# A change to a kernel

A Trainium2 kernel in Tile. Each change is traced through the code before it is run; then its result is given, and at the end why.

## The inputs

From the reference program:

~~~python
D_MODEL = 1024
BATCH = 1
SEQ = 128
DEPTH = 2
DEC_BATCH = 1
DEC_SEQ = 512
PAST_LEN = 256
GRID_W = 64
EPS = 1e-6
N_EVEN = (DEPTH + 1) // 2
N_ODD = DEPTH // 2
SSD_HEADS = 16
SSD_HEAD_DIM = 64
D_SSD = SSD_HEADS * SSD_HEAD_DIM
SSD_GROUPS = 2
SSD_STATE = 64
SSD_CONV_W = 4
SSD_CHUNK = 128
SSD_CONV_CH = D_SSD + 2 * SSD_GROUPS * SSD_STATE
ATT_HEADS = 8
ATT_HALF_DIM = 64
ATT_V_DIM = 2 * ATT_HALF_DIM
D_ATT = ATT_HEADS * ATT_V_DIM
Q_BLOCK = 128
ROPE_THETA = 10000.0
AXIS_ROT_DIM = ATT_HALF_DIM // 2
D_RNN = 1024
RNN_BLOCKS = 16
RNN_BLOCK_W = D_RNN // RNN_BLOCKS
RNN_CONV_W = 4
RG_C = 8.0
D_FF = 2816
FFN_CONV_W = 3
D_IN_EVEN = D_SSD + SSD_CONV_CH + 2 * SSD_HEADS + 3 * D_ATT
D_IN_ODD = 2 * D_RNN
kernel_name = 'hybrid_ssd_diffattn_rglru_dit_step'
~~~

The reference program's inputs, by name, type and shape:

~~~text
x_prompt: float32 [1, 128, 1024]
x_sample: float32 [1, 512, 1024]
c: float32 [1, 1024]
cache_attn_k: float32 [1, 1, 256, 8, 2, 64]
cache_attn_v: float32 [1, 1, 256, 8, 128]
state_ssd_fwd: float32 [1, 1, 16, 64, 64]
state_ssd_bwd: float32 [1, 1, 16, 64, 64]
state_lru_fwd: float32 [1, 1, 1024]
state_lru_bwd: float32 [1, 1, 1024]
c_ctx: float32 [1024]
w_mod: float32 [2, 1024, 6144]
b_mod: float32 [2, 6144]
norm_mix_g: float32 [2, 1024]
norm_ffn_g: float32 [2, 1024]
ssd_attn_w_in: float32 [1, 1024, 5408]
ssd_conv_w: float32 [1, 4, 1280]
ssd_conv_b: float32 [1, 1280]
ssd_a_log: float32 [1, 2, 16]
ssd_dt_bias: float32 [1, 2, 16]
ssd_d: float32 [1, 16]
ssd_norm_g: float32 [1, 1024]
diff_lambda: float32 [1, 4, 64]
diff_norm_g: float32 [1, 128]
ssd_attn_w_out: float32 [1, 2048, 1024]
lru_w_in: float32 [1, 1024, 2048]
lru_conv_w: float32 [1, 4, 1024]
lru_conv_b: float32 [1, 1024]
lru_wa: float32 [1, 2, 16, 64, 64]
lru_ba: float32 [1, 2, 1024]
lru_wx: float32 [1, 2, 16, 64, 64]
lru_bx: float32 [1, 2, 1024]
lru_lambda: float32 [1, 2, 1024]
lru_w_out: float32 [1, 1024, 1024]
ffn_w_up: float32 [2, 1024, 5632]
ffn_conv_w: float32 [2, 3, 5632]
ffn_conv_b: float32 [2, 5632]
ffn_w_down: float32 [2, 2816, 1024]
final_norm_g: float32 [1024]
~~~

## The kernel

This version passes the check below. Parts that the changes do not touch are left out, as marked.

~~~python
import heapq
import math
from contextlib import ExitStack
import concourse.bass as bass
import concourse.tile as tile
from concourse import mybir
from concourse._compat import with_exitstack
F32 = mybir.dt.float32
F32R = mybir.dt.float32r
AF = mybir.ActivationFunctionType
OP = mybir.AluOpType
AX = mybir.AxisListType.X
D = 1024
KD = D // 128
NP = 128
NS = 512
GAP = 2
S0 = NP + GAP
NT = S0 + NS
HALF = 322
OFF = 512 - HALF
EPS = 1e-6
D_FF = 2816
NF = D_FF // 128
HEADS = 8
PAST = 256
SWAP16 = list(range(16, 32)) + list(range(16))
CHUNKS = [(0, NP)] + [(S0 + 128 * i, S0 + 128 * (i + 1)) for i in range(NS // 128)]
STREAMS = ((0, slice(0, NP)), (1, slice(S0, NT)))
HALVES = ((0, HALF), (HALF, NT))
FF_CHUNKS = (5, 5, 4, 4, 4)
LRU = (9, 9, 23, 2, 10, 7, 9, 3)
class Core:
    pass
class Weights:
    def __init__(self, nc, pool, items):
        self.nc, self.pool, self.items = nc, pool, items
        self.loaded = self.parted = self.next = 0
        self.raw, self.parts = {}, {}
        self.n_raw, self.n_part = 3, 3
    def pump(self):
        while self.loaded < len(self.items) and self.loaded < self.parted + self.n_raw:
            ap, kt, w = self.items[self.loaded]
            t = self.pool.tile([128, 8, 128], F32, name="wraw", tag="wraw", bufs=self.n_raw)[:, :kt, :w]
            self.nc.sync.dma_start(t, ap.rearrange("(k p) c -> p k c", p=128))
            self.raw[self.loaded] = t
            self.loaded += 1
    def ahead(self):
        self.pump()
        while self.parted < len(self.items) and self.parted < self.next + self.n_part:
            ap, kt, w = self.items[self.parted]
            raw = self.raw.pop(self.parted)
            hi = self.pool.tile([128, 8, 128], F32R, name="whi", tag="whi", bufs=self.n_part)[:, :kt, :w]
            lo = self.pool.tile([128, 8, 128], F32R, name="wlo", tag="wlo", bufs=self.n_part)[:, :kt, :w]
            self.nc.scalar.copy(hi, raw)
            self.nc.gpsimd.tensor_sub(lo, raw, hi.bitcast(F32))
            self.parts[self.parted] = (hi, lo)
            self.parted += 1
            self.pump()
    def get(self):
        if self.next >= self.parted:
            self.ahead()
        p = self.parts.pop(self.next)
        self.next += 1
        return p
class Mods:
    def __init__(self, nc, pool, todo):
        self.nc, self.pool, self.todo = nc, pool, todo
        self.loaded = self.next = 0
        self.raw = {}
        self.n_first, self.first = 0, None
        self.late = None
    def pump(self):
        while self.loaded < len(self.todo):
            first = self.loaded < self.n_first
            if self.loaded >= (self.next + 16 if first else max(self.next, self.n_first) + 2):
                break
            ap = self.todo[self.loaded][0]
            w = ap.shape[-1]
            pool, n = (self.first, 16) if first else (self.pool, 2)
            t = pool.tile([128, w], F32, name="mraw", tag="mraw", bufs=n)
            self.nc.sync.dma_start(t, ap)
            self.raw[self.loaded] = t
            self.loaded += 1
    def flush(self):
        if self.late:
            f, self.late = self.late, None
            f()
    def step(self):
        self.flush()
        if self.next < len(self.todo):
            self.todo[self.next][1](self.raw.pop(self.next))
            self.next += 1
            self.pump()
@with_exitstack
def tile_hybrid_step(ctx: ExitStack, tc: tile.TileContext, a, o):
# ... lines 97 to 100 left out
    PSUM = bass.MemoryType.PSUM
    const = ctx.enter_context(tc.tile_pool(name="const", bufs=1))
    keep = ctx.enter_context(tc.tile_pool(name="keep", bufs=1))
    wpool = ctx.enter_context(tc.tile_pool(name="weights", bufs=1))
    dpool = ctx.enter_context(tc.tile_pool(name="scratch", bufs=1, space=bass.MemoryType.DRAM))
    ident = const.tile([128, 128], F32, name="ident")
    tri = const.tile([128, 2, 128], F32, name="tri")
    ones = const.tile([128, 128], F32, name="ones")
    zeros = const.tile([128, 32], F32, name="zeros")
    expo = const.tile([128, 8], F32, name="expo")
    X = keep.tile([128, KD, NT], F32, name="X")
    hhi = [keep.tile([128, NT], F32R, name=f"hhi{i}") for i in range(KD)]
    hlo = [keep.tile([128, NT], F32R, name=f"hlo{i}") for i in range(KD)]
    k.sq = keep.tile([128, NT], F32, name="sq")
    PAR = []
    def rows(name, ap, n):
        PAR.append((name, ap, n))
    def vec(ap):
        return ap.rearrange("(r c) -> r c", c=128)
    rows("b_mod0", vec(a["b_mod"][0]), 48)
    rows("g_mix0", vec(a["norm_mix_g"][0]), 8)
    rows("g_ffn0", vec(a["norm_ffn_g"][0]), 8)
    rows("ssd_cw", a["ssd_conv_w"][0].rearrange("k (t c) -> (k t) c", c=128), 40)
    rows("ssd_cb", vec(a["ssd_conv_b"][0]), 10)
    rows("ssd_g", vec(a["ssd_norm_g"][0]), 8)
    rows("diff_g", vec(a["diff_norm_g"][0]), 1)
    rows("ffn_cw0", a["ffn_conv_w"][0].rearrange("k (t c) -> (k t) c", c=128), 132)
    rows("ffn_cb0", vec(a["ffn_conv_b"][0]), 44)
    rows("b_mod1", vec(a["b_mod"][1]), 48)
    rows("g_mix1", vec(a["norm_mix_g"][1]), 8)
    rows("g_ffn1", vec(a["norm_ffn_g"][1]), 8)
    rows("lru_cw", a["lru_conv_w"][0].rearrange("k (t c) -> (k t) c", c=128), 32)
    rows("lru_cb", vec(a["lru_conv_b"][0]), 8)
    rows("lru_ba", a["lru_ba"][0].rearrange("d (t c) -> (d t) c", c=128), 16)
    rows("lru_bx", a["lru_bx"][0].rearrange("d (t c) -> (d t) c", c=128), 16)
# ... lines 136 to 138 left out
    rows("ffn_cw1", a["ffn_conv_w"][1].rearrange("k (t c) -> (k t) c", c=128), 132)
    rows("ffn_cb1", vec(a["ffn_conv_b"][1]), 44)
    rows("g_fin", vec(a["final_norm_g"]), 8)
    total = sum(n for _, _, n in PAR)
    nblk = (total + 127) // 128
    PC = const.tile([128, nblk * 128], F32, name="PC")
    pcol = {}
    def par(name, i=0, n=1):
        return PC[:, pcol[name] + i:pcol[name] + i + n]
    nc.scalar.dma_start(ident, a["k_const"][:, 0:128])
    nc.vector.memset(ones, 1.0)
    nc.vector.memset(zeros, 0.0)
    nc.gpsimd.memset(expo, -0.5)
    nc.vector.memset(X[:, :, NP:S0], 0.0)
    for t in hhi + hlo:
        nc.scalar.copy(t[:, NP:S0], zeros[:, :GAP])
    modc = [const.tile([128, 2, 48], F32, name=f"modc{l}") for l in range(2)]
    acol = [[const.tile([128, 2, KD], F32, name=f"acol{l}{w}") for w in range(2)] for l in range(2)]
    scp = const.tile([128, KD, 32], F32, name="scp")
    acc_pool = ctx.enter_context(tc.tile_pool(name="acc", bufs=1))
    def fma(out, in0, scalar, in1, op0=OP.mult, op1=OP.add, **kw):
        nc.vector.scalar_tensor_tensor(out, in0, scalar, in1, op0=op0, op1=op1, **kw)
    def make_mod(l, part, kt, half=None):
        j0, nj = (0, 4) if half is None else (2 * half, 2)
        np_ = 32 * nj
        def run(raw):
            if half is None:
                m = small()
            elif kt == 0:
# ... lines 168 to 170 left out
            for j in range(nj):
                nc.tensor.matmul(m[32 * j:32 * j + 32, :256], scp[:, kt, :], raw[:, j * 256:(j + 1) * 256],
                                 start=half is None or kt == 0, stop=half is None or kt == KD - 1)
            if half is not None and kt < KD - 1:
                return
            if half is not None or kt == 0:
                k.macc = acc_pool.tile([128, 256], F32, name="macc", tag="macc", bufs=2)
                nc.vector.tensor_copy(k.macc[:np_], m[:np_, :256])
            else:
                nc.vector.tensor_add(k.macc, k.macc, m[:, :256])
            if kt == KD - 1:
                M.late = lambda acc=k.macc: finish(acc)
        def finish(acc):
            t2 = small()
            for t in range(2):
                nc.tensor.transpose(t2[:, np_ * t:np_ * t + np_], acc[:np_, 128 * t:128 * t + 128], ident[:np_, :np_])
            tv = t2[:, :2 * np_].rearrange("p (t j r) -> p j t r", t=2, j=nj)
            i0, n = 8 * part + 2 * j0, 2 * nj
# ... lines 189 to 192 left out
            if part in (1, 4):
                g = par(("g_mix" if part == 1 else "g_ffn") + str(l), 2 * j0, n)
                for s in range(2):
                    fma(acol[l][part // 4][:, s, 2 * j0:2 * j0 + n], modc[l][:, s, i0:i0 + n], 1.0, g,
                        op0=OP.add, op1=OP.mult)
        return run
    items = []
    def add_w(ap, r0, kt, c0, w=128):
        items.append((ap[r0:r0 + 128 * kt, c0:c0 + w], kt, w))
    def map_rows(l, part, kt, c0, w):
        return a["w_mod"][l, kt * 128:(kt + 1) * 128, part * 1024 + c0:part * 1024 + c0 + w]
    todo = [(map_rows(0, part, kt, 512 * half, 512), make_mod(0, part, kt, half))
            for half in range(2) for part in (1, 0) for kt in range(KD)]
    n_first = len(todo)
    todo += [(map_rows(l, part, kt, 0, 1024), make_mod(l, part, kt))
             for l in range(2) for part in range(6) if l or part > 1 for kt in range(KD)]
    mctx = ExitStack()
    M = Mods(nc, mctx.enter_context(tc.tile_pool(name="maps", bufs=1, side="right")), todo)
    M.n_first = n_first
# ... lines 212 to 220 left out
    for h in range(HEADS):
        for b in (2336, 3360, 4384):
            add_w(w_in, 0, 8, b + 128 * h)
    for half in range(2):
        for n in range(8):
            add_w(w_out, 1024 * half, 8, 128 * n)
    def early(c):
        return FF_CHUNKS[c] - 1 if 0 < c < len(FF_CHUNKS) - 1 else FF_CHUNKS[c]
# ... lines 229 to 235 left out
        def ups(c, j0, j1):
            for j in range(starts[c] + j0, starts[c] + j1):
                add_w(up, 0, 8, 128 * j)
                add_w(up, 0, 8, D_FF + 128 * j)
        def downs(c):
            for n in range(8):
                add_w(dn, 128 * starts[c], FF_CHUNKS[c], 128 * n)
# ... lines 243 to 257 left out
    W = Weights(nc, wpool, items)
    k.bg, k.events, k.clock, k.count = [], [], 0, 0
    def after(n, f):
        heapq.heappush(k.events, (k.clock + n, k.count, f))
        k.count += 1
    def tick(n=1):
        k.clock += n
        while k.events and k.events[0][0] <= k.clock:
            heapq.heappop(k.events)[2]()
        for e in list(k.bg):
            e[1] -= n
            while e[1] <= 0:
                try:
                    e[1] += next(e[0])
                except StopIteration:
                    k.bg.remove(e)
                    break
    def spawn(gen):
        e = [gen, 0]
        k.bg.append(e)
        return e
    def until(cond):
        while not cond():
            assert k.bg or k.events
            tick(1)
    def drain(*es):
        until(lambda: not any(e in k.bg for e in es))
    def mm3(ps, w, x, c0, c1, p0, start, stop):
        (whi, wlo), (xhi, xlo) = w, x
        nc.tensor.matmul(ps[:whi.shape[-1], p0:p0 + c1 - c0], whi, xhi[:, c0:c1], start=start, stop=False)
        nc.tensor.matmul(ps[:whi.shape[-1], p0:p0 + c1 - c0], whi, xlo[:, c0:c1], start=False, stop=False)
        nc.tensor.matmul(ps[:whi.shape[-1], p0:p0 + c1 - c0], wlo, xhi[:, c0:c1], start=False, stop=stop)
    def wk(w, kt):
        return w[0][:, kt], w[1][:, kt]
    def wide():
        return k.psum.tile([128, 1024], F32, name="wide", tag=k.wide_tag, bufs=k.wide_bufs)
# ... lines 294 to 297 left out
        for _ in range(n):
# ... lines 299 to 308 left out
    H = list(zip(hhi, hlo))
    def split_into(pair, src, n0=0, n1=NT, lo_eng=None):
        hi, lo = pair
        nc.scalar.copy(hi[:, n0:n1], src)
        (lo_eng or nc.vector).tensor_sub(lo[:, n0:n1], src, hi[:, n0:n1].bitcast(F32))
    def conv(pool, ps, cw, cb, ntaps, t, nt, tag, bufs):
        out = pool.tile([128, NT], F32, name=tag, tag=tag, bufs=bufs)
        conv_into(out, ps, cw, cb, ntaps, t, nt)
        return out
    def conv_into(out, ps, cw, cb, ntaps, t, nt):
        left = ntaps // 2
        nc.scalar.activation(out, ps, AF.Identity, scale=par(cw, left * nt + t), bias=par(cb, t))
        for j in range(ntaps):
            s = j - left
            if s < 0:
                fma(out[:, -s:], ps[:, :NT + s], par(cw, j * nt + t), out[:, -s:])
            elif s > 0:
                fma(out[:, :NT - s], ps[:, s:], par(cw, j * nt + t), out[:, :NT - s])
    def square_acc(src, first):
        if first:
            nc.scalar.activation(k.sq, src, AF.Square)
        else:
            t = k.tmp.tile([128, NT], F32, name="sqt", tag=k.sq_tag, bufs=k.n_sqt)
            nc.scalar.activation(t, src, AF.Square)
            nc.vector.tensor_add(k.sq, k.sq, t)
    def mtile(tag=None):
        if tag is None:
            tag = k.m_tags.pop(0)
            k.m_tags.append(tag)
        return k.psum.tile([128, 512], F32, name="mt", tag=tag, bufs=1)
    def small():
        return mtile("m" if k.narrow else None)
    def rstd_cols():
        m = mtile()
        for c, (c0, c1) in enumerate(CHUNKS):
            nc.tensor.matmul(m[:, 16 * c:16 * c + 16], k.sq[:, c0:c1], ones[:, :16], start=True, stop=True)
        v = acc_pool.tile([128, 5], F32, name="msq", tag="msq", bufs=2)
        nc.vector.tensor_scalar(v, m[:, 0:80:16], 1.0 / D, EPS, op0=OP.mult, op1=OP.add)
        r = acc_pool.tile([128, 5], F32, name="rstd", tag="rstd", bufs=2)
        nc.gpsimd.tensor_tensor(r, v, expo[:, :5], op=OP.pow)
        return r
    def rstd_rows():
        r = rstd_cols()
        if k.wide_tag == "s":
            w = wide()
            rs, rp = w[:, 512:], w[:, :512]
        else:
            rs, rp = mtile(), mtile()
        for c in range(5):
            out = rp[:, :128] if c == 0 else rs[:, 128 * (c - 1):128 * c]
            nc.tensor.matmul(out, r[:, c:c + 1].to_broadcast([128, 128]), ident, start=True, stop=True)
        return rp[:, :128], rs
    def normed(src, A, B):
        rr = rstd_rows()
        ts = {}
        def low(kt):
            t = ts.pop(kt)
            if kt % 2 or not B:
                (nc.gpsimd if kt % 2 else nc.vector).tensor_sub(hlo[kt], t, hhi[kt].bitcast(F32))
                return
            for s, cols in STREAMS:
                fma(hlo[kt][:, cols], t[:, cols], B(s, kt), hhi[kt][:, cols].bitcast(F32), op0=OP.add, op1=OP.subtract)
        for kt in range(KD):
            t = ts[kt] = k.tmp.tile([128, NT], F32, name="sqt", tag=k.sq_tag, bufs=k.n_sqt)
            if kt % 2 or not B:
                nc.gpsimd.memset(t[:, NP:S0], 0.0)
            for s, cols in STREAMS:
                fma(t[:, cols], rr[s], A(s, kt), src[:, kt, cols], op0=OP.mult, op1=OP.mult)
                if B and kt % 2:
                    nc.scalar.activation(t[:, cols], t[:, cols], AF.Identity, bias=B(s, kt))
# ... lines 379 to 382 left out
            if kt:
                low(kt - 1)
        low(KD - 1)
    def modulated(l, which):
        normed(X, lambda s, kt: acol[l][which][:, s, kt:kt + 1],
               lambda s, kt: modc[l][:, s, 24 * which + kt:24 * which + kt + 1])
    def add_gated(ps, n, l, part):
        for s, cols in STREAMS:
            fma(X[:, n, cols], ps[:, cols], modc[l][:, s, 8 * part + n:8 * part + n + 1], X[:, n, cols])
    k.n_sqt, k.sq_tag = 3, "sqt"
    def psum_plan(pool, narrow):
        k.psum = pool
        k.m_tags = ["m", "o"]
        k.narrow = narrow
        k.wide_tag, k.wide_bufs = ("s", 2) if narrow else ("g", 3)
    sctx = ExitStack()
    def small_loads():
        pool = sctx.enter_context(tc.tile_pool(name="state", bufs=1, side="right"))
        dtb = pool.tile([128, 32], F32, name="dtb")
        nega = pool.tile([128, 32], F32, name="nega")
        dcol = pool.tile([128, 8], F32, name="dcol")
        def bcast(ap, n):
            return bass.AP(tensor=ap.tensor, offset=ap.offset, ap=[[0, 128], [1, n]])
        nc.gpsimd.dma_start(dtb, bcast(a["ssd_dt_bias"], 32))
        nc.gpsimd.dma_start(nega, bcast(a["ssd_a_log"], 32))
        for s in range(2):
            d = a["ssd_d"]
            nc.gpsimd.dma_start(dcol[64 * s:64 * s + 64],
                                bass.AP(tensor=d.tensor, offset=d.offset + s, ap=[[0, 64], [2, 8]]))
        ends = []
        for d, nm in enumerate(("state_ssd_fwd", "state_ssd_bwd")):
            t = pool.tile([128, 4, 2, 64], F32, name=f"ends{d}")
            for g in range(2):
                nc.gpsimd.dma_start(t[:, :, g], a[nm][0, 0, 8 * g:8 * g + 8].rearrange("(j h) p n -> (h p) j n", j=4))
            ends.append(t)
        return dtb, nega, dcol, ends
    xd = dpool.tile([128, KD, NT], F32, name="xd")
    def start():
        with ExitStack() as st:
            pool = st.enter_context(tc.tile_pool(name="p0", bufs=1))
            M.first = pool
            crow = pool.tile([16, 128], F32, name="crow")
            nc.scalar.dma_start(crow[0:8], vec(a["c"][0]))
            nc.scalar.dma_start(crow[8:16], vec(a["c_ctx"]))
            xt = pool.tile([128, 5, D], F32, name="xt")
            for c in range(5):
                nc.sync.dma_start(xt[:, c], a["x_sample"][0, 128 * c - 128:128 * c] if c else a["x_prompt"][0])
            for _ in range(16):
                M.pump()
            prow = [pool.tile([128, 128], F32, name=f"prow{i}") for i in range(nblk)]
            if total % 128:
                nc.gpsimd.memset(prow[-1], 0.0)
            at = 0
            for name, ap, n in PAR:
                pcol[name] = at
                i = 0
                while i < n:
                    b, r = divmod(at + i, 128)
                    m = min(n - i, 128 - r)
                    nc.sync.dma_start(prow[b][r:r + m], ap[i:i + m])
                    i += m
                at += n
            W.pump()
            M.pump()
            def params(b):
                m = k.psum.tile([128, 512], F32, name="pp", tag="g", bufs=2)
                nc.tensor.transpose(m[:, :128], prow[b], ident)
                nc.vector.tensor_copy(PC[:, 128 * b:128 * b + 128], m[:, :128])
            m = mtile("m")
            nc.tensor.transpose(m[:, :16], crow, ident[:16, :16])
            th = pool.tile([128, 16], F32, name="th")
            nc.scalar.activation(th, m[:, :16], AF.Tanh, scale=0.5)
            s2 = pool.tile([128, 16], F32, name="s2")
            fma(s2, th, 1.0, m[:, :16], op0=OP.add, op1=OP.mult)
            nc.vector.memset(scp, 0.0)
            nc.vector.tensor_scalar(scp[:, :, 0:2], s2.rearrange("p (s k) -> p k s", s=2), 0.5, None, op0=OP.mult)
            xn = pool.tile([128, KD, NT], F32, name="xn")
            sums = pool.tile([128, 5], F32, name="sums")
            rs = pool.tile([128, 5], F32, name="rs")
            for c, (c0, c1) in enumerate(CHUNKS):
                junk = pool.tile([128, D], F32, name="junk", tag="junk", bufs=1)
                if c % 2:
                    fma(junk, xt[:, c], 1.0, xt[:, c], op0=OP.mult, op1=OP.mult, accum_out=sums[:, c:c + 1])
                else:
                    nc.scalar.activation(junk, xt[:, c], AF.Square, accum_out=sums[:, c:c + 1])
                g = wide()
                for kt in range(KD):
                    nc.tensor.transpose(g[:, 128 * kt:128 * kt + 128], xt[:, c, 128 * kt:128 * kt + 128], ident)
                nc.scalar.copy(X[:, :, c0:c1], g.rearrange("p (k t) -> p k t", k=KD))
                nc.vector.tensor_scalar(rs[:, c:c + 1], sums[:, c:c + 1], 1.0 / D, EPS, op0=OP.mult, op1=OP.add)
                nc.gpsimd.tensor_tensor(rs[:, c:c + 1], rs[:, c:c + 1], expo[:, :1], op=OP.pow)
                m = k.psum.tile([128, 512], F32, name="rr", tag="g", bufs=2)
                nc.tensor.matmul(m[:, :128], rs[:, c:c + 1].to_broadcast([128, 128]), ident, start=True, stop=True)
                nc.vector.tensor_mul(xn[:, :, c0:c1], X[:, :, c0:c1], m[:, None, :128].to_broadcast([128, KD, 128]))
            nc.gpsimd.dma_start(tri, a["k_const"][:, 128:384].rearrange("p (a b) -> p a b", a=2))
            k.given = small_loads()
            W.ahead()
            def scaled(kt):
                t = pool.tile([128, NT], F32, name="xs", tag="xs", bufs=2)
                nc.gpsimd.memset(t[:, NP:S0], 0.0)
                for s, cols in STREAMS:
                    A, B = acol[0][0][:, s, kt:kt + 1], modc[0][:, s, kt:kt + 1]
                    nc.scalar.activation(hhi[kt][:, cols], xn[:, kt, cols], AF.Identity, scale=A, bias=B)
                    nc.vector.tensor_scalar(t[:, cols], xn[:, kt, cols], A, B, op0=OP.mult, op1=OP.add)
                (nc.gpsimd if kt % 2 else nc.vector).tensor_sub(hlo[kt], t, hhi[kt].bitcast(F32))
            def blocks():
                params(0)
                for half in range(2):
                    for _ in range(16):
                        M.step()
                    M.flush()
                    for kt in range(4 * half, 4 * half + 4):
                        scaled(kt)
                    if half == 0:
                        nc.scalar.dma_start(xd, X)
                        for b in range(1, nblk):
                            params(b)
                    for kt in range(4 * half, 4 * half + 4):
                        yield H[kt]
            return gemm(blocks(), 2, KD)
    def softplus(pool, out, x, sign, n):
        t = pool.tile([128, 4, n], F32, name="sp", tag="xw", bufs=1)
        ax, e, z, p = [t[:, i] for i in range(4)]
        nc.scalar.activation(ax, x, AF.Abs)
        nc.scalar.activation(e, ax, AF.Exp, scale=-1.0)
        nc.vector.tensor_scalar(ax, e, 2.0, None, op0=OP.add)
        nc.vector.reciprocal(z, ax)
        nc.vector.tensor_mul(z, z, e)
        nc.vector.tensor_mul(ax, z, z)
        nc.vector.tensor_scalar(p, ax, 1.0 / 15, None, op0=OP.mult)
        for c in (13, 11, 9, 7, 5, 3):
            fma(p, p, 1.0 / c, ax, op0=OP.add, op1=OP.mult)
        fma(p, p, 1.0, z, op0=OP.add, op1=OP.mult)
        nc.vector.tensor_scalar(e, x, float(sign), 0.0, op0=OP.mult, op1=OP.max)
        fma(out, p, 2.0, e, op0=OP.mult, op1=OP.add)
    def half_unit(xs, evac):
        W.ahead()
        w = W.get()
        for c0, c1 in HALVES:
            ps = k.psum.tile([128, 512], F32, name="gh", tag="g", bufs=2)
            for kt, x in enumerate(xs):
                mm3(ps, wk(w, kt), x, c0, c1, 0, kt == 0, kt == len(xs) - 1)
                tick(1)
            evac(ps[:, :c1 - c0], c0, c1)
        M.step()
        W.ahead()
    lam_init = 0.8 - 0.6 * math.exp(0.0)
    def to_tokens(T, src, t):
        g = wide()
        for c, (c0, c1) in enumerate(CHUNKS):
            nc.tensor.transpose(g[:, 128 * c:128 * c + 128], src[:, c0:c1], ident)
        nc.scalar.copy(T[:, :, 128 * t:128 * t + 128], g[:, :640].rearrange("p (c f) -> p c f", c=5))
    def ssd(ctx2, ps):
        pool = k.tmp = ctx2.enter_context(tc.tile_pool(name="ssd", bufs=1))
        order = [0, 4, 1, 5, 2, 6, 3, 7]
        dtb, nega, dcol, ends = k.given
        nc.scalar.activation(nega, nega, AF.Exp)
        nc.vector.tensor_scalar(nega, nega, -1.0, None, op0=OP.mult)
        BT = conv(pool, ps[0], "ssd_cw", "ssd_cb", 4, 8, 10, "E", 4)
        CT = conv(pool, ps[1], "ssd_cw", "ssd_cb", 4, 9, 10, "CT", 1)
        nc.scalar.activation(BT, BT, AF.Silu)
        nc.scalar.activation(CT, CT, AF.Silu)
        dtT = pool.tile([32, NT], F32, name="dtT", tag="dtT")
        def dt_out(p, c0, c1):
            nc.scalar.copy(dtT[:, c0:c1], p[:32])
        half_unit(H, dt_out)
        dt = pool.tile([128, 160], F32, name="dt")
        acs = pool.tile([128, 160], F32, name="acs")
        wst = pool.tile([128, 160], F32, name="wst")
        cd = pool.tile([128, 5, 2, 8], F32, name="cd")
        Btok = pool.tile([128, 5, 128], F32, name="Btok")
        CBm = pool.tile([128, 5, 2, 2, 128], F32, name="CBm")
        acsT = pool.tile([32, 640], F32, name="acsT", tag="dtT")
        ad = dpool.tile([32, 640], F32, name="ad")
        xtk, zt, Ms, Cs = {}, {}, {}, {}
        k.y_done = 0
        def col(v, c, d, t, h):
            i = 32 * c + 16 * d + 2 * t + h
            return v[:, i:i + 1]
        def prep():
            m = mtile()
            for c, (c0, c1) in enumerate(CHUNKS):
                nc.tensor.transpose(m[:, 32 * c:32 * c + 32], dtT[:, c0:c1], ident[:32, :32])
            x = pool.tile([128, 160], F32, name="dA")
            nc.vector.tensor_add(x.rearrange("p (c h) -> p c h", c=5), m[:, :160].rearrange("p (c h) -> p c h", c=5),
                                 dtb[:, None, :].to_broadcast([128, 5, 32]))
            softplus(pool, dt, x, 1, 160)
            nc.vector.tensor_mul(x.rearrange("p (c h) -> p c h", c=5), dt.rearrange("p (c h) -> p c h", c=5),
                                 nega[:, None, :].to_broadcast([128, 5, 32]))
            yield 8
            m, m2 = mtile(), mtile()
            for c in range(5):
                for d in range(2):
                    q = slice(32 * c + 16 * d, 32 * c + 16 * d + 16)
                    nc.tensor.matmul(m[:, q], tri[:, d], x[:, q], start=True, stop=True)
            nc.tensor.matmul(m2[:, :160], ones, x, start=True, stop=True)
            nc.scalar.copy(acs, m[:, :160])
# ... lines 580 to 608 left out
        def heads(t, d, n, part, c0, nt):
            src = ad[16 * d + 2 * t:16 * d + 2 * t + 2, c0:]
            nc.sync.dma_start(part, bass.AP(tensor=src.tensor, offset=src.offset, ap=[[0, n], [640, 2], [1, nt]]))
        def mask_terms():
# ... lines 613 to 615 left out
            def load(t):
                es = []
                for d in range(2):
                    e = pool.tile([128, 2, 640], F32, name="E", tag="E", bufs=4)
                    heads(t, d, 128, e, 0, 640)
                    es.append(e)
                pend[t] = es
            load(order[0])
            for i, t in enumerate(order):
# ... lines 625 to 643 left out
                if i % 2 == 0:
# ... lines 645 to 647 left out
                    for d in range(2):
                        q = pool.tile([128, 2, 512], F32, name="Cs", tag="Cs", bufs=2)
# ... lines 650 to 657 left out
                mm = Ms[t] = pool.tile([128, 2, 640], F32, name="M", tag="M", bufs=2)
                nc.gpsimd.tensor_add(mm, es[0], es[1])
                yield 3
        def y_terms():
            for i in range(4):
# ... lines 663 to 665 left out
                S = [[None] * 5, [None] * 5]
                ms = []
                for d in range(2):
                    xw = pool.tile([128, 2, 5, 2, 64], F32, name="xw", tag="xw", bufs=1)
# ... lines 670 to 681 left out
                    fin = pool.tile([128, 128], F32, name="fin", tag="fin", bufs=2)
# ... lines 683 to 687 left out
                    s = S[d][cs[1]] = pool.tile([128, 128], F32, name="S", tag="S", bufs=12)
                    nc.vector.tensor_copy(s, m2[:, :128])
                    nc.scalar.copy(ends[d][:, i], m2[:, 128:256].rearrange("p (g n) -> p g n", g=2))
                    for n in range(1, 4):
                        c, c2 = cs[n], (cs[n] + 1 if d == 0 else cs[n] - 1)
                        s = S[d][c2] = pool.tile([128, 128], F32, name="S", tag="S", bufs=12)
# ... lines 694 to 731 left out
        def tokens(t):
            g = wide()
            for c, (c0, c1) in enumerate(CHUNKS):
                nc.tensor.transpose(g[:, 128 * c:128 * c + 128], X[:, t, c0:c1], ident)
            x = pool.tile([128, 5, 128], F32, name="xtk", tag="xtk", bufs=4)
            nc.scalar.copy(x, g[:, :640].rearrange("p (c f) -> p c f", c=5))
            xtk[t] = x
        for what, t in plan:
# ... lines 740 to 745 left out
            else:
                until(lambda: k.z_done >= n_z - 1)
                z = pool.tile([128, NT], F32, name="zt", tag="zt", bufs=2)
                def z_out(p, c0, c1):
                    nc.scalar.activation(z[:, c0:c1], p, AF.Silu)
# ... lines 751 to 764 left out
    def attention(ctx2, OT):
        pool = k.tmp = ctx2.enter_context(tc.tile_pool(name="att", bufs=1))
        k.n_sqt = 2
        k.m_tags = ["m"]
        rope = pool.tile([128, 2, NS], F32, name="rope")
        nc.sync.dma_start(rope, a["k_rope"].rearrange("p (a t) -> p a t", a=2))
        lp = pool.tile([128, 4, 64], F32, name="lp")
        d = a["diff_lambda"]
        nc.gpsimd.dma_start(lp, bass.AP(tensor=d.tensor, offset=d.offset, ap=[[0, 128], [64, 4], [1, 64]]))
        lv = pool.tile([128, 2], F32, name="lv")
        ls = pool.tile([128, 64], F32, name="ls")
# ... lines 776 to 778 left out
        nlam = pool.tile([128, 1], F32, name="nlam")
        nc.vector.tensor_sub(nlam, lv[:, 1:2], lv[:, 0:1])
        nc.vector.tensor_scalar(nlam, nlam, -lam_init, None, op0=OP.add)
        subg = pool.tile([128, 1], F32, name="subg")
        nc.vector.tensor_scalar(subg, par("diff_g"), 1.0 - lam_init, None, op0=OP.mult)
        def rope_split(f, nm):
            sw = pool.tile([128, NS], F32, name="sw", tag="sw", bufs=2)
            nc.vector.stream_shuffle(sw, f, SWAP16)
            nc.gpsimd.tensor_mul(sw, sw, rope[:, 1])
            nc.vector.tensor_mul(f, f, rope[:, 0])
            nc.vector.tensor_add(f, f, sw)
            hi = pool.tile([128, NS], F32R, name=nm + "hi", tag=nm + "hi", bufs=2)
            lo = pool.tile([128, NS], F32R, name=nm + "lo", tag=nm + "lo", bufs=2)
            split_into((hi, lo), f, 0, NS)
            return hi, lo
        def project(h):
            st = Core()
            pk = pool.tile([128, 2, 128], F32, name="pk", tag="pk", bufs=2)
            st.pv = pool.tile([128, 2, 128], F32, name="pv", tag="pv", bufs=2)
            nc.gpsimd.dma_start(pk, a["cache_attn_k"][0, 0, :, h].rearrange("(i p) c d -> p i (c d)", p=128))
            nc.gpsimd.dma_start(st.pv, a["cache_attn_v"][0, 0, :, h].rearrange("(i p) e -> p i e", p=128))
            for nm in "qk":
                f = pool.tile([128, NS], F32, name="f", tag="f", bufs=2)
                fp = pool.tile([128, NP], F32, name="fp" + nm, tag="fp" + nm, bufs=2)
                def out(p, c0, c1):
                    if c0 == 0:
                        nc.scalar.copy(fp, p[:, :NP])
                        nc.scalar.copy(f[:, :c1 - S0], p[:, S0:c1])
                    else:
                        nc.scalar.copy(f[:, c0 - S0:], p)
# ... lines 809 to 811 left out
                if nm == "k":
# ... lines 813 to 816 left out
                    hi = pool.tile([128, PAST], F32R, name="pkhi", tag="pkhi", bufs=2)
                    lo = pool.tile([128, PAST], F32R, name="pklo", tag="pklo", bufs=2)
                    split_into((hi, lo), m[:, :PAST], 0, PAST)
                    nk = pool.tile([128, 128], F32, name="nk", tag="nk", bufs=2)
# ... lines 821 to 823 left out
            f = pool.tile([128, NT], F32, name="vf", tag=k.sq_tag, bufs=k.n_sqt)
            def outv(p, c0, c1):
                nc.scalar.copy(f[:, c0:c1], p)
            half_unit(H, outv)
            st.v = pool.tile([128, 5, 128], F32, name="v", tag="v", bufs=2)
# ... lines 829 to 837 left out
        def softmax_part(s, p, mx, sm):
            nc.vector.reduce_max(mx, s, axis=AX)
            nc.vector.tensor_scalar(mx, mx, -0.125, None, op0=OP.mult)
            nc.scalar.activation(p, s, AF.Exp, bias=mx, scale=0.125, accum_out=sm)
        def soften(p, sm, n):
            r = pool.tile([128, 2], F32, name="rs", tag="rs", bufs=2)
            nc.vector.reciprocal(r, sm)
            nc.vector.tensor_mul(r[:, 1:2], r[:, 1:2], nlam)
            nc.vector.tensor_scalar(p[0][:, :n], p[0][:, :n], r[:, 0:1], None, op0=OP.mult)
            fma(p[0][:, :n], p[1][:, :n], r[:, 1:2], p[0][:, :n])
        def stats():
            return [pool.tile([128, 2], F32, name=n, tag=n, bufs=2) for n in ("mx", "sm")]
        def scores(u, c):
# ... lines 851 to 866 left out
            p = pool.tile([128, NS + PAST], F32, name="p", tag="p", bufs=4)
# ... lines 868 to 871 left out
        def flip(u):
            n = 6 if u[1] < 4 else 1
            s = wide()
            for i in range(n):
                nc.tensor.transpose(s[:, 128 * i:128 * i + 128], u[3][:, 128 * i:128 * i + 128], ident)
            pt = pool.tile([128, 6, 128], F32, name="pt", tag="pt", bufs=2)
            u.append(pt)
            ptf = pt.rearrange("p a b -> p (a b)")
            h = 64 * n
            nc.scalar.copy(ptf[:, :h], s[:, :h])
            nc.vector.tensor_copy(ptf[:, h:2 * h], s[:, h:2 * h])
        def values(u):
            st, j, pt = sts[u[0]], u[1], u[5]
            if j in (0, 4):
                st.o = k.psum.tile([128, 512], F32, name="oo", tag="o", bufs=1)
            if j == 4:
                nc.tensor.matmul(st.o[:, :128], pt[:, 0], st.v[:, 0], start=True, stop=True)
                return
            for i in range(6):
                v = st.v[:, 1 + i] if i < 4 else st.pv[:, i - 4]
                nc.tensor.matmul(st.o[:, 128 * j:128 * j + 128], pt[:, i], v, start=i == 0, stop=i == 5)
        def normalize(src, n):
            w = 128 * n
            sq = pool.tile([128, 512], F32, name="osq", tag="sw", bufs=2)
            v = pool.tile([128, 4], F32, name="ov", tag="ov", bufs=2)
            on = pool.tile([128, 512], F32, name="on", tag="on", bufs=1)
# ... lines 898 to 904 left out
            return on
        def place(on, n, dst):
            m = mtile()
            for j in range(n):
                nc.tensor.transpose(m[:, 128 * j:128 * j + 128], on[:, 128 * j:128 * j + 128], ident)
            nc.scalar.activation(dst, m[:, :128 * n], AF.Copy, scale=subg)
# ... lines 911 to 944 left out
        def residual(n, last):
            def out(p, c0, c1):
                for s, cols in STREAMS:
                    b0, b1 = max(c0, cols.start), min(c1, cols.stop)
                    if b0 < b1:
                        fma(X[:, n, b0:b1], p[:, b0 - c0:b1 - c0], modc[0][:, s, 16 + n:17 + n], X[:, n, b0:b1])
            half_unit(H, out)
            if last:
                square_acc(X[:, n], n == 0)
# ... lines 954 to 962 left out
    with ExitStack() as ev:
        psum_plan(ev.enter_context(tc.tile_pool(name="ps1", bufs=1, space=PSUM)), True)
# ... lines 965 to 967 left out
        evp = ev.enter_context(tc.tile_pool(name="ev", bufs=1))
        OT = evp.tile([128, KD, NT], F32, name="OT")
        with ExitStack() as c2:
            attention(c2, OT)
    def ffn(l, final=None):
        with ExitStack() as st:
            psum_plan(st.enter_context(tc.tile_pool(name=f"psf{l}", bufs=1, space=PSUM)), False)
            pool = k.tmp = st.enter_context(tc.tile_pool(name=f"ffn{l}", bufs=1))
            modulated(l, 1)
            hid, vals = {}, {}
            def up_out(j, gate, ps):
                c = conv(pool, ps, f"ffn_cw{l}", f"ffn_cb{l}", 3, j + NF * gate, 2 * NF, "gc" if gate else "vc", 2)
                if not gate:
                    vals[j] = c
                    return
                nc.scalar.activation(c, c, AF.Silu)
                nc.vector.tensor_mul(c, c, vals.pop(j))
                hi = pool.tile([128, NT], F32R, name="hidh", tag="hidh", bufs=9)
                lo = pool.tile([128, NT], F32R, name="hidl", tag="hidl", bufs=9)
                split_into((hi, lo), c)
                hid[j] = (hi, lo)
            ups = [(j, g) for c, n in enumerate(FF_CHUNKS) for j in range(ffn_starts[c], ffn_starts[c] + n)
                   for g in range(2)]
            def up(n):
                js = [ups.pop(0) for _ in range(n)]
                for (j, g), ps in zip(js, gemm(H, n)):
                    up_out(j, g, ps)
            def down(c, last):
                xs = [hid.pop(j) for j in range(ffn_starts[c], ffn_starts[c] + FF_CHUNKS[c])]
                for n in range(8):
                    ps = gemm(xs, 1)[0]
                    for s, cols in STREAMS:
                        fma(X[:, n, cols], ps[:, cols], modc[l][:, s, 40 + n:41 + n], X[:, n, cols])
                    if last:
                        square_acc(X[:, n], n == 0)
                        if final:
                            final(n)
# ... lines 1005 to 1017 left out
    def odd():
        with ExitStack() as st:
            psum_plan(st.enter_context(tc.tile_pool(name="psl", bufs=1, space=PSUM)), False)
            pool = k.tmp = st.enter_context(tc.tile_pool(name="lru", bufs=1))
            k.n_sqt, k.sq_tag = 4, "t0"
            bd = [pool.tile([128, 2, 2, 128], F32, name=f"bd{i}") for i in range(2)]
            for b in bd:
                nc.gpsimd.memset(b, 0.0)
            cols = pool.tile([128, 6, 2, 8], F32, name="lcols")
# ... lines 1027 to 1033 left out
            last = pool.tile([128, 2, 8], F32, name="last")
            def col(i, d, t):
                return cols[:, i, d, t:t + 1]
            def gates_in(t):
                b = bd[t % 2]
                for i, nm in enumerate(("lru_wa", "lru_wx")):
                    for s in range(2):
                        r = slice(64 * s, 64 * s + 64)
                        nc.sync.dma_start(b[r, :, i, r], a[nm][0, :, 2 * t + s].rearrange("d k j -> k d j"))
            def tmp(tag, bufs=1):
                return pool.tile([128, NT], F32, name=tag, tag=tag, bufs=bufs)
            gys = {}
            def recur(t, ps):
                xr = conv(pool, ps, "lru_cw", "lru_cb", 4, t, 8, "xr", 3)
                v = Core()
                def parts():
                    v.xp = (pool.tile([128, NT], F32R, name="xh", tag="xh", bufs=2),
                            pool.tile([128, NT], F32R, name="xl", tag="xl", bufs=2))
                    split_into(v.xp, xr)
                def blocks():
                    b = bd[t % 2]
                    v.bh = pool.tile([128, 2, 2, 128], F32R, name="bh", tag="bh", bufs=2)
                    v.bl = pool.tile([128, 2, 2, 128], F32R, name="bl", tag="bl", bufs=2)
                    nc.scalar.copy(v.bh, b)
                    nc.gpsimd.tensor_sub(v.bl, b, v.bh.bitcast(F32))
                    if t < 6:
                        gates_in(t + 2)
                hs = []
                def product(d, i):
                    if i == 0:
                        hs.append([])
                    w = tmp("t%d" % i, 4)
                    hs[d].append(w)
                    for c0, c1 in HALVES:
                        ps = mtile()
                        mm3(ps, (v.bh[:, d, i], v.bl[:, d, i]), v.xp, c0, c1, 0, True, True)
                        nc.scalar.activation(w[:, c0:c1], ps[:, :c1 - c0], AF.Tanh, scale=0.5,
                                             bias=col(hba if i == 0 else hbx, d, t))
                def decay(d):
                    t1 = hs[d][0]
                    inv, e = tmp("inv", 2), tmp("e", 4)
                    nc.scalar.activation(inv, t1, AF.Exp, scale=col(s4, d, t), bias=col(s4, d, t))
                    nc.scalar.activation(t1, t1, AF.Tanh, scale=col(s2, d, t), bias=col(s2, d, t))
                    hs[d] += [inv, e]
                def forms(d):
                    t1, t2, inv, e = hs[d]
                    fma(t2, t2, 1.0, xr, op0=OP.add, op1=OP.mult)
                    nc.vector.tensor_scalar(inv, inv, 0.5, 0.5, op0=OP.mult, op1=OP.add)
                    fma(e, t1, 1.0, inv, op0=OP.subtract, op1=OP.mult)
                    fma(inv, e, 2.0, inv, op0=OP.add, op1=OP.mult)
                    nc.gpsimd.tensor_mul(t2, t2, inv)
                    fma(e, t1, 1.0, inv, op0=OP.add, op1=OP.mult)
                def roots():
                    for t1, t2, inv, e in hs:
                        nc.scalar.activation(t1, t1, AF.Sqrt, scale=-1.0)
                    for t1, t2, inv, e in hs:
                        nc.gpsimd.tensor_mul(t2, t2, t1)
                        nc.gpsimd.memset(e[:, NP:S0], 0.0)
                        nc.gpsimd.memset(t2[:, NP:S0], 0.0)
                def scan(d):
                    t1, t2, inv, e = hs[d]
                    if d == 0:
                        nc.vector.tensor_copy(t2[:, S0 - 1:S0], par("h0", t))
                        nc.vector.tensor_tensor_scan(t1, e, t2, 0.0, op0=OP.mult, op1=OP.add)
                        nc.vector.tensor_copy(last[:, 0, t:t + 1], t1[:, NP - 1:NP])
                        return
                    nc.vector.tensor_tensor_scan(t1[:, ::-1], e[:, ::-1], t2[:, ::-1], par("h1", t),
                                                 op0=OP.mult, op1=OP.add)
                    nc.vector.tensor_copy(last[:, 1, t:t + 1], t1[:, 0:1])
                    nc.gpsimd.tensor_add(hs[0][0], hs[0][0], t1)
                def gated():
                    fma(gys[t], hs[0][0], 0.5, gys[t], op0=OP.mult, op1=OP.mult)
                    k.scanned = t + 1
# ... lines 1107 to 1119 left out
            def gelu(t, ps):
                g = gys[t] = tmp("gy", 8)
                nc.scalar.activation(g, ps, AF.Square)
                c = math.sqrt(2 / math.pi)
                nc.vector.tensor_scalar(g, g, c * 0.044715, c, op0=OP.mult, op1=OP.add)
                nc.vector.tensor_mul(g, g, ps)
                after(5, lambda: nc.scalar.activation(g, g, AF.Tanh))
                after(7, lambda: fma(g, g, 1.0, ps, op0=OP.add, op1=OP.mult))
# ... lines 1128 to 1149 left out
            lt = pool.tile([16, 128], F32, name="lt")
# ... lines 1151 to 1160 left out
    with ExitStack() as fin:
        fp = fin.enter_context(tc.tile_pool(name="fin", bufs=1, side="right"))
        yt = fp.tile([128, 5, D], F32, name="yt")
        wait = []
        def final(n):
# ... lines 1166 to 1178 left out
            xg = k.tmp.tile([128, NT], F32, name="xg", tag=k.sq_tag, bufs=k.n_sqt)
            nc.scalar.activation(xg, X[:, n], AF.Copy, scale=par("g_fin", n))
            wait.append((n, xg))
        ffn(1, final)
_INS = ["x_prompt", "x_sample", "c", "cache_attn_k", "cache_attn_v", "state_ssd_fwd", "state_ssd_bwd",
# ... lines 1184 to 1188 left out
_OUTS = [("y_prompt", (1, 128, 1024)), ("y_sample", (1, 512, 1024)), ("new_attn_k", (1, 1, 128, 8, 2, 64)),
# ... lines 1190 to 1205 left out
def kernel(**inputs):
# ... lines 1207 to 1213 left out
    given = {n: _np.ascontiguousarray(inputs[n]) for n in _INS}
    given.update(_tables())
    for name, x in given.items():
        arrays[f"in_{name}_dram"] = x
        args[name] = nc.dram_tensor(f"in_{name}_dram", x.shape, _mybir.dt.from_np(x.dtype), kind="ExternalInput").ap()
    for name, shape in _OUTS:
        outs[name] = nc.dram_tensor(f"out_{name}_dram", shape, F32, kind="ExternalOutput").ap()
# ... lines 1221 to 1225 left out
~~~

## The check

Each version is built for the chip and then run in the instruction-level simulator with its race detector on. The run must end, and the outputs must be finite and agree with the reference within bounds. A version can fail by a data race, a semaphore race, a deadlock, NaN or inf, wrong values, a read of memory that it has not written, or a refusal by the build. The simulator fills memory that was never written with NaN and refuses most reads of bytes that still belong to an earlier tile. Tile gives a tile its slot at its first write; tiles of one tag take their slots in the order in which the code first writes them, while other ready work may be reordered; a deadlock over slots is found when the kernel is built. The race detector takes semaphore waits and drains, with what follows from them, as order. Queue order serves between TensorE's matmuls and transposes, except in the row-tile case below; on another engine it does not order a compute instruction's write after an earlier compute instruction's read, whatever the distance. It also counts as data races, when nothing orders them, two engines on one PSUM bank and 32-partition quadrant, reads included; two matmuls from different row tiles of one tiling mode into one bank and quadrant; and two Pool instructions in which different Q7 cores both read or both write the same 16 partitions, the cores being counted from each operand's start partition. A wait on an engine's compute instruction covers its earlier compute instructions. Most reads of SBUF or PSUM bytes last written under another tensor's name are refused, padding included.

## Change 1, to the kernel above

~~~diff
--- before.py
+++ after.py
@@ -145,7 +145,6 @@
     pcol = {}
     def par(name, i=0, n=1):
         return PC[:, pcol[name] + i:pcol[name] + i + n]
-    nc.scalar.dma_start(ident, a["k_const"][:, 0:128])
     nc.vector.memset(ones, 1.0)
     nc.vector.memset(zeros, 0.0)
     nc.gpsimd.memset(expo, -0.5)
@@ -422,32 +421,37 @@
             pool = st.enter_context(tc.tile_pool(name="p0", bufs=1))
             M.first = pool
             crow = pool.tile([16, 128], F32, name="crow")
-            nc.scalar.dma_start(crow[0:8], vec(a["c"][0]))
-            nc.scalar.dma_start(crow[8:16], vec(a["c_ctx"]))
+            nc.sync.dma_start(ident, a["k_const"][:, 0:128])
+            nc.sync.dma_start(crow[0:8], vec(a["c"][0]))
+            nc.sync.dma_start(crow[8:16], vec(a["c_ctx"]))
             xt = pool.tile([128, 5, D], F32, name="xt")
             for c in range(5):
                 nc.sync.dma_start(xt[:, c], a["x_sample"][0, 128 * c - 128:128 * c] if c else a["x_prompt"][0])
-            for _ in range(16):
-                M.pump()
             prow = [pool.tile([128, 128], F32, name=f"prow{i}") for i in range(nblk)]
             if total % 128:
                 nc.gpsimd.memset(prow[-1], 0.0)
             at = 0
+            loads = []
             for name, ap, n in PAR:
                 pcol[name] = at
                 i = 0
                 while i < n:
                     b, r = divmod(at + i, 128)
                     m = min(n - i, 128 - r)
-                    nc.sync.dma_start(prow[b][r:r + m], ap[i:i + m])
+                    loads.append((b, prow[b][r:r + m], ap[i:i + m]))
                     i += m
                 at += n
-            W.pump()
-            M.pump()
+            def param_loads(eng, blocks):
+                for b, dst, ap in loads:
+                    if b in blocks:
+                        eng.dma_start(dst, ap)
             def params(b):
                 m = k.psum.tile([128, 512], F32, name="pp", tag="g", bufs=2)
                 nc.tensor.transpose(m[:, :128], prow[b], ident)
                 nc.vector.tensor_copy(PC[:, 128 * b:128 * b + 128], m[:, :128])
+            M.pump()
+            param_loads(nc.scalar, (0,))
+            W.pump()
             m = mtile("m")
             nc.tensor.transpose(m[:, :16], crow, ident[:16, :16])
             th = pool.tile([128, 16], F32, name="th")
@@ -459,24 +463,29 @@
             xn = pool.tile([128, KD, NT], F32, name="xn")
             sums = pool.tile([128, 5], F32, name="sums")
             rs = pool.tile([128, 5], F32, name="rs")
+            def unit_rows(c):
+                c0, c1 = CHUNKS[c]
+                m = k.psum.tile([128, 512], F32, name="rr", tag="g", bufs=2)
+                nc.tensor.matmul(m[:, :128], rs[:, c:c + 1].to_broadcast([128, 128]), ident, start=True, stop=True)
+                nc.vector.tensor_mul(xn[:, :, c0:c1], X[:, :, c0:c1], m[:, None, :128].to_broadcast([128, KD, 128]))
             for c, (c0, c1) in enumerate(CHUNKS):
                 junk = pool.tile([128, D], F32, name="junk", tag="junk", bufs=1)
                 if c % 2:
                     fma(junk, xt[:, c], 1.0, xt[:, c], op0=OP.mult, op1=OP.mult, accum_out=sums[:, c:c + 1])
                 else:
                     nc.scalar.activation(junk, xt[:, c], AF.Square, accum_out=sums[:, c:c + 1])
+                nc.vector.tensor_scalar(rs[:, c:c + 1], sums[:, c:c + 1], 1.0 / D, EPS, op0=OP.mult, op1=OP.add)
+                nc.gpsimd.tensor_tensor(rs[:, c:c + 1], rs[:, c:c + 1], expo[:, :1], op=OP.pow)
                 g = wide()
                 for kt in range(KD):
                     nc.tensor.transpose(g[:, 128 * kt:128 * kt + 128], xt[:, c, 128 * kt:128 * kt + 128], ident)
                 nc.scalar.copy(X[:, :, c0:c1], g.rearrange("p (k t) -> p k t", k=KD))
-                nc.vector.tensor_scalar(rs[:, c:c + 1], sums[:, c:c + 1], 1.0 / D, EPS, op0=OP.mult, op1=OP.add)
-                nc.gpsimd.tensor_tensor(rs[:, c:c + 1], rs[:, c:c + 1], expo[:, :1], op=OP.pow)
-                m = k.psum.tile([128, 512], F32, name="rr", tag="g", bufs=2)
-                nc.tensor.matmul(m[:, :128], rs[:, c:c + 1].to_broadcast([128, 128]), ident, start=True, stop=True)
-                nc.vector.tensor_mul(xn[:, :, c0:c1], X[:, :, c0:c1], m[:, None, :128].to_broadcast([128, KD, 128]))
-            nc.gpsimd.dma_start(tri, a["k_const"][:, 128:384].rearrange("p (a b) -> p a b", a=2))
-            k.given = small_loads()
-            W.ahead()
+                if c:
+                    unit_rows(c - 1)
+                for _ in range(3 * (c > 0)):
+                    M.step()
+            unit_rows(4)
+            params(0)
             def scaled(kt):
                 t = pool.tile([128, NT], F32, name="xs", tag="xs", bufs=2)
                 nc.gpsimd.memset(t[:, NP:S0], 0.0)
@@ -486,14 +495,17 @@
                     nc.vector.tensor_scalar(t[:, cols], xn[:, kt, cols], A, B, op0=OP.mult, op1=OP.add)
                 (nc.gpsimd if kt % 2 else nc.vector).tensor_sub(hlo[kt], t, hhi[kt].bitcast(F32))
             def blocks():
-                params(0)
                 for half in range(2):
-                    for _ in range(16):
+                    while M.next < 16 + 16 * half:
                         M.step()
                     M.flush()
                     for kt in range(4 * half, 4 * half + 4):
                         scaled(kt)
                     if half == 0:
+                        param_loads(nc.sync, range(1, nblk))
+                        nc.gpsimd.dma_start(tri, a["k_const"][:, 128:384].rearrange("p (a b) -> p a b", a=2))
+                        k.given = small_loads()
+                    else:
                         nc.scalar.dma_start(xd, X)
                         for b in range(1, nblk):
                             params(b)
~~~

### Trace

1. The diff, in order.
   - The `ident` load leaves the scalar queue at setup. It goes to `nc.sync` at the head of `start()`, before the two `crow` loads, which also move to sync.
   - The sixteen `M.pump()` calls before `prow` become one later call. The row loads are collected in `loads` and issued by `param_loads`: block 0 on scalar, the rest on sync in half 0.
   - `unit_rows(c)` holds the `rr` matmul (tag `g`, 2 bufs) and the `xn` multiply. It runs one trip late, with `unit_rows(4)` after the loop.
   - The `rs` arithmetic moves ahead of the transposes into `wide()` (tag `s`).
   - Three `M.step()` calls are added to each trip with c > 0.
   - `tri`, `small_loads()` and `W.ahead()` leave their place. The first two go to half 0 and `W.ahead()` is gone.
   - `params(0)` moves from the head of `blocks()` to after the chunk loop.
   - The `for _ in range(16)` becomes `while M.next < 16 + 16 * half`. The `xd` store and `params(1..)` move to half 1.

2. Who writes `ident` before its first read? The first printed use in `start()` is `nc.tensor.transpose(m[:, :16], crow, ident[:16, :16])`, below the sync loads. Tile makes the transpose wait on the DMA. The Trainium skill (DMA page) says two DMAs on one queue are not ordered, but each destination here is distinct and each reader waits on completion. This closes.

3. Does one `M.pump()` load as much as sixteen did? `pump` is a `while` loop. With `next = 0` and `n_first = 32`, it stops at `self.loaded >= self.next + 16`, so one call loads indices 0 to 15 into the 16 `mraw` slots of `M.first`. The extra calls did nothing. Each later `step` pops one raw tile, increments `next` and pumps one more, whose slot is freed by the popped tile's matmuls. Closed.

4. Are the `loads` entries complete? Each holds `(b, prow[b][r:r + m], ap[i:i + m])`. Block 0 is rows 0 to 127: `b_mod0` 0–47, `g_mix0` 48–55, `g_ffn0` 56–63, `ssd_cw` 64–103, `ssd_cb` 104–113, `ssd_g` 114–121, `diff_g` 122, then the first 5 rows of `ffn_cw0`. Every row of `prow[0]` is therefore written before `params(0)` transposes it. The other blocks are loaded in half 0 and transposed in half 1. The last block keeps its memset ahead of its DMAs.

5. Does the delayed `unit_rows` read anything late or early? Trip 0 computes `rs[:, 0:1]` and copies X columns 0–127. Trip 1 calls `unit_rows(0)`, a middle trip 3 calls `unit_rows(2)`, and after trip 4 comes `unit_rows(4)`. `sums` for c is written by the square with `accum_out` just above the `rs` line. All five chunks of `xn` are written before `scaled`, and the gap columns of `xn` are not read there, since `scaled` goes by `STREAMS`. `rs` is SBUF, so the Pool `pow` is legal. This closes.

6. Now the added steps. The loop `for _ in range(3 * (c > 0))` gives no step at c = 0, then:
   - c = 1: indices 0, 1, 2
   - c = 2: 3, 4, 5
   - c = 3: 6, 7, 8
   - c = 4: 9, 10, 11

   `scp` was written above the loop, so the matmuls of `run` have their stationary operand. `todo` begins with half 0, part 1, kt 0 to 7, so index 7 is `make_mod(0, 1, 7, 0)`.

7. What does index 7 leave behind? `half` is 0 and `kt == KD - 1`, so `run` does not return early. It copies `m[:np_, :256]` to `macc` and sets `M.late = lambda acc=k.macc: finish(acc)`.

8. When does that `finish` run? `step` begins with `self.flush()`, so the third step of trip c = 3 (index 8) calls it, with l = 0, part = 1, j0 = 0, n = 4. The printed end reads `if part in (1, 4): g = par(("g_mix" ...) + str(l), 2 * j0, n)`. That is `PC[:, 48:52]`, followed by `fma(acol[0][0][:, s, 0:4], modc[0][:, s, 8:12], 1.0, g, ...)` for s = 0 and 1.

9. Who has written `PC[:, 48:52]` at that point? `PC` is a `const` tile, and the only printed writer is `nc.vector.tensor_copy(PC[:, 128 * b:128 * b + 128], m[:, :128])` in `params(b)`. The call `params(0)` now stands after `unit_rows(4)`, behind all five trips. No other call comes earlier. `pcol` is filled, so the Python lookup succeeds and hides nothing. Formerly `params(0)` ran at the head of `blocks()`, before any `M.step()`.

10. Can scheduling save it? Tile takes dependencies from the order in which the code traces accesses. The read traced first has no producer, and the later `tensor_copy` becomes a write that must wait for that read. Reordering cannot move the write ahead. The read therefore meets bytes that nobody has filled, on every schedule. `acol[0][0]` for kt 0–3 would take NaN from it, and `scaled(0)` would carry that into `hhi[0]`, but the unwritten read comes first.

11. Remaining places.
    - The omitted `W.ahead()`: `get` calls `self.ahead()` when `self.next >= self.parted`, so it stays supplied.
    - `small_loads()` opens pool `state` on the right side after `maps`, the same stack order as before. `k.given` and `tri` are read in the ssd phase.
    - The `xd` store in half 1 still sees X unmodified in the printed lines.
    - The PSUM tile held over kt 0–7 is allocated in lines left out (168 to 170), so its tag against `rr` and `wide` cannot be checked.
    - The while bounds give 4 more steps in half 0 and 16 in half 1, ending at 32.

12. Weighing. The early read of `PC` in `finish` is certain by program order and is met in the chunk loop, before any output or later stage. The unseen PSUM tag is only a possibility. The forecast is a refusal on a read of never-written memory at the `fma` on `g_mix0`, with NaN downstream as the less likely label.

Verdict before the run: it reads memory that it has not written, or goes out of bounds (chance of passing: 3 in 100).

### Result

The version read memory that it had not written, or went out of bounds.

~~~text
RuntimeError: Attempt to read data for sbuf tensor PC_91 (id: 29) accessed memory that's uninitialized
~~~

## Trying a fix

Step 9 found it: `PC_91` is the `const` tile `PC`, whose first 128 columns only `params(0)` writes, after trip c = 4. The `finish` of index 7 reads them in trip c = 3. The call must precede the first `M.step()`, which is in trip c = 1.

~~~diff
--- before.py
+++ after.py
@@ -483,8 +483,9 @@
                 if c:
                     unit_rows(c - 1)
+                if c == 1:
+                    params(0)
                 for _ in range(3 * (c > 0)):
                     M.step()
             unit_rows(4)
-            params(0)
             def scaled(kt):
                 t = pool.tile([128, NT], F32, name="xs", tag="xs", bufs=2)
~~~

`params(0)` now writes `PC[:, 0:128]` before any step, so every block-0 read in `finish` has a producer, and the interleaved steps stay. Its `pp` tile enters tag `g` between `rr` tiles and before the held accumulator opens, and adds no slot. The remaining risks are the accumulator's tag in left-out lines and, in half 1, the later blocks, transposed while `gemm` likely holds its sums. Both look modest. Chance of passing: 85 in 100.

The patched version passed the check.

The run confirms that the refused read is gone and that no second fault shows in the simulator; the patched version was not run on a chip. The patch cures the fault by giving the read a producer. "The call must precede the first `M.step()`" is too strong: by the code it has to precede the trip-3 `step` for map 8, which flushes `finish`. TensorE's queue now meets block 0's transpose in trip 1. Forecast points on the accumulator and `gemm` guessed at left-out lines.

## Why change 1 failed

The rule that decides the case comes from the tools: Tile takes dependencies from program order, so a read traced before its write has no producer to wait for. Before the change, `params(0)` headed `blocks()`, ahead of any `M.step()`, and that placement protected the reads in `finish`. By the code a chip would be harmed too: `acol[0][0]` would be computed from whatever SBUF held, and `scaled` uses it. This was not run.

The trace in hindsight. Steps 6 to 9 decided it, and step 9 names the cause. Step 3 is false where it says "Each later `step` pops one raw tile, increments `next` and pumps one more". The sixteenth step loads map 31 and then, since the bound becomes `max(16, 32) + 2 = 34`, also maps 32 and 33; the steps that follow, up to `next = 32`, load none. This does not touch the cause. Step 12 places the refusal at the `fma` on `g_mix0`; that was a guess, since part of `finish` is left out and the message names only the tensor. Step 11 left open the PSUM tile held over `kt` 0–7. The patched version keeps the stepped loop and passes, so that doubt is settled for the simulator, not for a chip.

To carry over. When deferred work such as `M.step()` is pulled earlier, or a call that fills a tile is moved later, follow each callback, including those held back in `M.late`, to every tile it reads, and check that the filling call, here `params(0)`, is still traced before it.
